# A change to a kernel

A Trainium2 kernel in raw Bass. Each change is traced through the code before it is run; then its result is given, and at the end why.

## The inputs

From the reference program:

~~~python
D_MODEL = 1024
BATCH = 1
SEQ = 256
DEPTH = 2
GRID_W = 64
CTX_LEN = 256
N_HEADS_A = 4
DH_A = 64
DV_A = 2 * DH_A
WIDTH_A = N_HEADS_A * DV_A
N_HEADS_B = 4
DK_B = 64
DV_B = 64
WIDTH_BK = N_HEADS_B * DK_B
WIDTH_B = N_HEADS_B * DV_B
FN_GROUPS = 4
FN_GROUP_DIM = 64
WIDTH_C = FN_GROUPS * FN_GROUP_DIM
MIX_WIDTH = WIDTH_A + WIDTH_B + WIDTH_C
PROJ_SIZES = (WIDTH_A, WIDTH_A, WIDTH_A, WIDTH_BK, WIDTH_BK, WIDTH_BK, WIDTH_B, WIDTH_B, WIDTH_C)
PROJ_WIDTH = 3 * WIDTH_A + 3 * WIDTH_BK + 2 * WIDTH_B + WIDTH_C
D_FF = 2816
CONV_W = 3
Q_BLOCK = 128
CHUNK = 64
ROPE_BASE = 10000.0
EPS = 1e-6
N_MIXERS = 2
CONV_EXPAND = 2
CONV_WIDTH = D_MODEL * CONV_EXPAND
CONV_K = 3
HEAD_DIM = 64
HEADS_PER_GROUP = D_MODEL // HEAD_DIM
DILATED_GROUPS = ((128, 1), (512, 4), (2048, 16))
N_GROUPS = len(DILATED_GROUPS)
ATTN_WIDTH = HEADS_PER_GROUP * HEAD_DIM
QKV_COLS = N_GROUPS * 3 * ATTN_WIDTH
BLOCK = 128
N_BUCKETS = 32
MAX_DISTANCE = 2048
N_CONV_LAYERS = (DEPTH + 1) // 2
def setup_inputs(seed=0):
    out = dict(first_inputs(seed))
    for name, value in second_inputs(seed + 1).items():
        if name != "x":
            out[name + "_2"] = value
    return out
def setup_inputs(seed=0):
    import zlib
    import numpy as np
    out = dict(_drawn_inputs(seed))
    spreads = {}
    factors = {'lam_qk': 4.407,
     'subln_w': 3.04,
     'hgrn_norm_w': 6.316,
     'conv_b': 4.745,
     'attn_norm_2': 2.802,
     'attn_q_gain_2': 6.793,
     'attn_k_gain_2': 6.529}
    for name, (base, spread) in spreads.items():
        noise = np.random.default_rng([zlib.crc32(name.encode()), seed]).standard_normal(out[name].shape)
        drawn = base * np.exp(spread * noise) if base else spread * noise
        out[name] = __import__('jax').numpy.asarray(drawn.astype(out[name].dtype))
    for name, factor in factors.items():
        out[name] = (out[name] * factor).astype(out[name].dtype)
    return out
~~~

## The kernel

This version passes the check below. Parts that the changes do not touch are left out, as marked.

~~~python
import math
from contextlib import ExitStack
import numpy as np
import concourse.bass as bass
from concourse import mybir
F32 = mybir.dt.float32
F32R = mybir.dt.float32r
U8 = mybir.dt.uint8
ALU = mybir.AluOpType
ACT = mybir.ActivationFunctionType
AX = mybir.AxisListType
P = 128
DM = 1024
KT = DM // P
SEQ = 256
NT = 4
# ... lines 17 to 23 left out
NG = 3
NH = 16
LEVELS = 8
BANKS = 8
SLOTS = 3
# ... lines 29 to 34 left out
def scan_matrices():
    u, tau = np.arange(P)[:, None], np.arange(P)[None, :]
    out = np.zeros((P, 2, 9, P), np.float32)
    for level in range(1, LEVELS):
# ... lines 39 to 45 left out
def level_masks():
    s, t = np.arange(P)[:, None], np.arange(P)[None, :]
    out = np.zeros((P, 2, LEVELS, P), np.float32)
    out[:, 0, 0] = out[:, 1, 0] = s == t
    for level in range(1, LEVELS):
# ... lines 51 to 75 left out
def constants():
# ... lines 77 to 79 left out
    scale = 1.0 / math.sqrt(SEQ * 64)
    both = np.concatenate([np.cos(ang), np.sin(ang)], axis=1) * scale
    dft_seq = both.reshape(2, P, 512).transpose(1, 0, 2).reshape(P, -1).astype(np.float32)
# ... lines 83 to 91 left out
    wide = np.concatenate([ident, ident[::-1], sel.reshape(P, -1), means, dft_seq, dft_cos, dft_sin, rotate_matrix(), cos, sin,
# ... lines 93 to 102 left out
    return np.ascontiguousarray(wide), level_masks(), hot, tab
class Signal:
    def __init__(self, sem, keys):
        self.sem = sem
        self.count = {k: i + 1 for i, k in enumerate(keys)}
    def after(self, key):
        return self.count[key]
# ... lines 110 to 112 left out
    def one(self):
        self.n += 1
        return 1
def program(nc, A, wide_c, mask_c, hot_c, tab_c, out):
    ctx = ExitStack()
    def sb(name, cols, dt=F32, rows=P):
        return ctx.enter_context(nc.sbuf_tensor(name, [rows, cols], dt))
    def sem(name):
        return ctx.enter_context(nc.semaphore(name))
    with ctx:
        def at_top(name, cols, dt, above):
            return nc.alloc_sbuf_tensor_at(name, [P, cols], dt, offset=top + 4 * above)
        top = (nc.sbuf_top - 4 * (SLOTS * SLOT + 2 * KT * 512)) // 32 * 32
        ring = at_top("weights", SLOTS * SLOT, F32, 0)
        ring_lo = at_top("weights_low", SLOTS * SLOT, F32R, 0)
        ht_hi = at_top("normed_t_high", KT * 512, F32R, SLOTS * SLOT)
        ht_lo = at_top("normed_t_low", KT * 512, F32R, SLOTS * SLOT + KT * 512)
        ht_r = at_top("mixer_scratch", KT * 512, F32, SLOTS * SLOT)
        ht_b = at_top("mixer_scratch_2", KT * 512, F32, SLOTS * SLOT + KT * 512)
        ring_hi = sb("weights_high", HIGH * SLOT, F32R)
        res = sb("residual", NT * DM)
        arena = sb("arena", 12288)
        mg = sb("merge_and_gates", 6144)
        scr = sb("scratch", 3840)
        wide = sb("wide_consts", 128 * 4 + 128 + 1024 + 256 + 128 + 512 + 2304)
        masks = sb("level_masks_sb", 2 * LEVELS * P, U8)
# ... lines 139 to 142 left out
        ps = ctx.enter_context(nc.psum_tensor("acc", [P, BANKS, 512], F32))
        RES = res[:, :].rearrange("p (t n) -> p t n", t=NT)
# ... lines 145 to 147 left out
        XS = mg[:, 0:4096].rearrange("p (t n) -> p t n", t=NT)
# ... lines 149 to 155 left out
        VA = arena[:, 0:2048].rearrange("p (t n) -> p t n", t=NT)
        GL = arena[:, 2048:4096].rearrange("p (t n) -> p t n", t=NT)
        IH = arena[:, 4096:5120].rearrange("p (t n) -> p t n", t=NT)
        GH = arena[:, 5120:6144].rearrange("p (t n) -> p t n", t=NT)
        UF = arena[:, 6144:7168].rearrange("p (t n) -> p t n", t=NT)
        QA = arena[:, 7168:9216].rearrange("p (h n) -> p h n", h=NH_A)
        KA = arena[:, 9216:11264].rearrange("p (h n) -> p h n", h=NH_A)
        QH = arena[:, 11264:12288].rearrange("p (k n) -> p k n", k=2)
        HF = arena[:, 0:FT * 512].rearrange("p (f n) -> p f n", f=FT)
        YC = arena[:, 0:ET * SEQ].rearrange("p (f n) -> p f n", f=ET)
        QK2 = arena[:, :].rearrange("p (g a h n) -> p g a h n", g=NG, a=2, h=8)
        at = [0]
# ... lines 168 to 173 stand in the diff
        means = part(wide, 128)
        dft_seq = part(wide, 1024).rearrange("p (k n) -> p k n", k=2)
        dft_cos, dft_sin, rot = part(wide, 128), part(wide, 128), part(wide, 128)
        cosT, sinT = part(wide, 256), part(wide, 256)
        m0 = at[0]
        SM = part(wide, 2304).rearrange("p (d l n) -> p d l n", d=2, l=9)
        BIAS = wide[:, m0:m0 + 2304].rearrange("p (b g n) -> p b g n", b=3, g=NG)
        MASK = masks[:, :].rearrange("p (d l n) -> p d l n", d=2, l=LEVELS)
        pos = [0]
        def sm(n):
            return part(small, n, pos)
        ssq, rstd, EPS_COL = sm(4), sm(4), sm(1)
        modt = sm(128).rearrange("p (l m k s) -> p l m k s", l=2, m=4, k=KT)
        csil = sm(16).rearrange("p (s k) -> p s k", s=2)
# ... lines 188 to 204 left out
        KTT = scr[:, 2048:2560].rearrange("p (b q n) -> p b q n", b=2, q=2)
        ACC = scr[:, 2560:3584].rearrange("p (d a h n) -> p d a h n", d=2, a=2, h=2)
        ST = scr[:, 3584:3840].rearrange("p (d q n) -> p d q n", d=2, q=2)
# ... lines 208 to 214 left out
        AT = arena[:, 6144:7168].rearrange("p (b n) -> p b n", b=2)
# ... lines 216 to 218 left out
        cond = cond_t[:, :].rearrange("p (k s) -> p k s", k=KT)
# ... lines 220 to 224 left out
        LG = scr[:, 0:1536].rearrange("p (b g n) -> p b g n", b=2, g=NG)
        E3 = scr[:, 1536:3072].rearrange("p (b n) -> p b n", b=2)
        Y2 = ht_r[:, 0:2048].rearrange("p (t n) -> p t n", t=2)
        YT2 = mg[:, 0:2048].rearrange("p (k n) -> p k n", k=KT)
        hot = res[0:32 + NG, 0:384]
        tabx = res[0:32 + NG, 384:384 + NG * NH]
        vec = res[0:NG * NH, 512:512 + 384]
        vec_d = nc.dram_tensor("bias_rows", [NG * NH, 384], F32, kind="Internal").ap()
        slot_in = [sem(f"slot_in{i}") for i in range(SLOTS)]
        slot_part = sem("slot_read_part_way")
        read_at, parts_read = [], [0]
# ... lines 236 to 241 stand in the diff
        s_wf = sem("fnet_in")
        s_gb = sem("gate_bias_in")
        s_fw = sem("final_weight_in")
        s_vec = sem("bias_rows_out")
        s_hot = sem("hot_in")
        s_bias = [sem(f"bias_in{i}") for i in range(3)]
        s_out = sem("result_out")
        vector_step, scalar_step, pool_step = sem("vector_step"), sem("scalar_step"), sem("pool_step")
        def S(name, keys):
            return Signal(sem(name), keys)
        NORMS = [("n1", 0), ("n2", 0), ("n1", 1), ("n2", 1), ("fn", 0), ("cn", 0), ("an", 0)]
        def norm_tiles(N):
            return range(NT) if N in (("n1", 0), ("n2", 0), ("n1", 1)) else range(2, NT)
        nk = [(N, t) for N in NORMS for t in norm_tiles(N)]
        squared = S("row_squares", nk)
        row_scale = S("row_scale", nk)
        scaled = S("scaled", [k for k in nk if k[0] != ("fn", 0)])
        res_new = S("residual_new", [("w_out", 0), ("w_down", 0), ("w_out", 1), ("w_down", 1), ("final", 0)])
        s_silu, c_ready = sem("silu_of_c"), sem("c_ready")
# ... lines 261 to 320 left out
        col = {"c": column(as_rows(A["c"].rearrange("a n -> (a n)")), 8), "cc": column(as_rows(A["c_ctx"]), 8)}
        for li in range(DEPTH):
            col["b_ada", li] = column(as_rows(A["b_ada"][li, :]), 48)
            col["n1", li] = column(as_rows(A["norm1_w"][li, :]), 8)
            col["n2", li] = column(as_rows(A["norm2_w"][li, :]), 8)
            col["subln", li] = column(A["subln_w"][li:li + 1, :], 1)
            for j in range(3):
                col["cw", li, j] = column(as_rows(A["conv_w"][li, j, :]), 2 * FT)
            col["cb", li] = column(as_rows(A["conv_b"][li, :]), 2 * FT)
        col["cn", 0] = column(as_rows(A["conv_norm_2"][0, :]), 8)
        col["an", 0] = column(as_rows(A["attn_norm_2"][0, :]), 8)
        for j in range(3):
            col["cw2", j] = column(as_rows(A["conv_w_2"][0, j, :]), ET)
        col["gain", 0] = column(A["attn_q_gain_2"][0, :, :], NG, True)
        col["gain", 1] = column(A["attn_k_gain_2"][0, :, :], NG, True)
        NCOL = ncol[0]
        assert NCOL <= 568
        small_ins = [(lam_rows.rearrange("p l a n -> p (l a n)"), A["lam_qk"].rearrange("l a n -> (l a n)").partition_broadcast(P)),
                     (hw.rearrange("p l n -> p (l n)"), A["hgrn_norm_w"].rearrange("l n -> (l n)").partition_broadcast(P))]
        for src, c, r, m, halves in col_loads:
            if halves:
                small_ins += [(rows[r:r + m, c, 0:64], src), (rows[r:r + m, c, 64:128], src)]
            else:
                small_ins.append((rows[r:r + m, c, :], src))
        def pcol(key, j=0):
            return cols[:, col[key] + j:col[key] + j + 1]
        def slot(n, t=None):
            return (ring if t is None else t)[:, (n % SLOTS) * SLOT:(n % SLOTS + 1) * SLOT]
# ... lines 349 to 362 left out
        def owed(N):
            return {"n1": 2 * N[1], "n2": 2, "cn": 2, "an": 2}[N[0]]
# ... lines 365 to 368 left out
        def plan_ada(li, n):
            by_columns(("ada", li, n), A["w_ada"][li, :, :], 256 * n)
# ... lines 371 to 375 left out
        for li in range(DEPTH):
            W = A["w_in"][li, :, :]
# ... lines 378 to 384 left out
            for c in range(2):
                for h in range(2):
                    by_rows(("w_out", li, c, h), A["w_out"][li, :, :], 512 * h, 4, 512 * c)
            for f2 in range(FT // 2):
                for a in range(2):
                    by_columns(("w_up", li, f2, a), A["w_up"][li, :, :], DFF * a + 256 * f2)
                    for lj in fill(("w_up", li), 2 * f2 + a):
                        plan_ada(*lj)
            for c in range(2):
                for r0, nrow in DOWN:
                    by_rows(("w_down", li, c, r0), A["w_down"][li, :, :], P * r0, nrow, 512 * c)
        C_IN = (1, 2, 3, 0)
        for e in range(ET // 2):
            for q in C_IN:
                by_columns(("c_in", e, q), A["conv_w_in_2"][0, :, :], CEXP * q + 256 * e)
        C_OUT = [(4 * i, 4) for i in range(ET // 4)]
        for c in range(2):
            for r0, nrow in C_OUT:
                by_rows(("c_out", c, r0), A["conv_w_out_2"][0, :, :], P * r0, nrow, 512 * c)
        W = A["attn_w_in_2"][0, :, :]
# ... lines 405 to 413 left out
        for c in range(2):
            for h in range(2):
                by_rows(("a_out", c, h), A["attn_w_out_2"][0, :, :], 512 * h, 4, 512 * c)
# ... lines 417 to 421 left out
        for li in range(DEPTH):
# ... lines 423 to 435 left out
        def full_after(key):
            return finished[key]
# ... lines 438 to 468 left out
        block = ctx.enter_context(nc.Block())
        @block.tensor
        def _(pe):
# ... lines 472 to 496 left out
            def release(part_way=None):
                if part_way is None:
# ... lines 499 to 503 left out
            def norm(N):
                first = True
                for k in range(KT):
                    o = open_group((N, k))
                    for t in norm_tiles(N):
                        if first:
                            pe.wait_ge(scaled.sem, scaled.after((N, t)))
                        last = pe.transpose(o[:, cols_of(t)], XS[:, t, k * P:(k + 1) * P], ident)
                    first = False
                    last.then_inc(full, 1)
            def wait_normed(N):
                pe.wait_ge(ht_done.sem, ht_done.after((N, KT - 1)))
            def ada(li, n):
                wh, wl = halves(weights(("ada", li, n)), KT)
                o = open_group(("ada", li, n))
                for k in range(KT):
                    pe.matmul(o[0:4, 0:256], cond[:, k, :], wh[:, k, :], start=(k == 0), stop=False)
                    last = pe.matmul(o[0:4, 0:256], cond[:, k, :], wl[:, k, :], start=False, stop=(k == KT - 1))
                last.then_inc(full, 1)
                release()
            def ada_spread(li, n):
# ... lines 525 to 530 left out
                else:
                    o = open_group(("mc", li, n))
# ... lines 533 to 543 left out
            def tok_out(key_of, name, tiles, n_of, c_of=cols_of):
                outs = {}
                for h in range(2):
                    wh, wl = halves(weights((*name, h)), 4)
                    for t in tiles:
# ... lines 549 to 558 left out
            def w_in(li):
                live = range(NT) if li == 0 else range(2, NT)
                xcols = slice(0, 512) if li == 0 else slice(256, 512)
                wait_normed(("n1", li))
                n = 0
                def after():
                    for lj in fill(("w_in", li), n):
                        ada(*lj)
                    for lj in spread(("w_in", li), n):
                        ada_spread(*lj)
                for name, cs in (("qa", xcols), ("ka", slice(0, 512))):
                    for h in range(2):
                        w = weights(("w_in", li, name, h))
                        for m in range(2):
                            t_out((name, li, 2 * h + m), w, m, cs)
# ... lines 574 to 579 stand in the diff
                        o = open_group(("rot", name, li, h))
                        pe.matmul(o[:, 0:256], rot, X[:, h, 256:512], start=True, stop=True).then_inc(full, 1)
                for name in ("va", "ihgh"):
                    for _ in tok_out(lambda t: (name, li, t), ("w_in", li, name), range(NT),
                                     lambda t: 256 if name == "ihgh" and t not in live else 512):
                        after()
                        n += 1
                w = weights(("w_in", li, "qh", 0))
                for p in range(2):
                    t_out(("qh", li, p), w, p, xcols)
                release()
                after()
# ... lines 592 to 798 left out
            def ffn(li):
                xcols = slice(0, 512) if li == 0 else slice(256, 512)
                live = range(NT) if li == 0 else range(2, NT)
                norm(("n2", li))
                wait_normed(("n2", li))
                for f2 in range(FT // 2):
                    for a in range(2):
                        w = weights(("w_up", li, f2, a))
                        for j in range(2):
                            t_out(("u", li, 2 * f2 + j, a), w, j, xcols)
                        release()
                        for lj in fill(("w_up", li), 2 * f2 + a):
                            ada(*lj)
# ... lines 812 to 818 stand in the diff
                o = open_group(("cols", c))
                pe.transpose(o[:, 0:n], rows[0:n, c, :], ident[0:n, 0:n]).then_inc(full, 1)
            pe.wait_ge(c_ready, 1)
            for n in range(9):
                for lj in fill("start", n):
                    ada(*lj)
                for lj in spread("start", n):
                    ada_spread(*lj)
            for li in range(DEPTH):
                norm(("n1", li))
                w_in(li)
                fourier(li)
# ... lines 831 to 834 left out
            norm(("cn", 0))
# ... lines 836 to 846 left out
            norm(("an", 0))
# ... lines 848 to 918 left out
                        last = pe.matmul(o[:, 0:64], E3[:, u % 2, c:c + P], V2[:, g, kt, h * 64:(h + 1) * 64],
                                         start=(j == 0), stop=(j == len(blocks) - 1))
                    last.then_inc(full, 1)
            for u in range(U - 8, U):
                pe.wait_ge(*taken_after(("o2", u)))
            for k in range(KT):
                o = open_group(("yT", k))
                for t in range(2):
                    last = pe.matmul(o[:, t * P:(t + 1) * P], Y2[:, t, k * P:(k + 1) * P], flip, start=True, stop=True)
                last.then_inc(full, 1)
            rows_twice(("a_out",), (2, 3), cols_of)
# ... lines 930 to 942 stand in the diff
                sp.dma_start(slot(n)[:, 0:k * m].rearrange("p (k n) -> p k n", k=k), src).then_inc(slot_in[n % SLOTS], 16)
            for c in range(2):
                for t in range(2):
                    sp.wait_ge(*taken_after(("a_out", c, 2 + t)))
                    sp.dma_start(out[0, t * P:(t + 1) * P, c * 512:(c + 1) * 512],
                                 RES[:, 2 + t, c * 512:(c + 1) * 512]).then_inc(s_out, 16)
            sp.wait_ge(s_out, 64)
        @block.gpsimd
        def _(pool):
            line = Line()
            def root(dst, mean):
                pool.tensor_scalar(dst, mean, EPS, None, ALU.add).then_inc(pool_step, line.one())
                pool.wait_ge(pool_step, line.n)
                return pool.tensor_tensor(dst, dst, minus_half[:, 0:mean.shape[1]], ALU.pow)
            def pow_norm(N):
                for t in norm_tiles(N):
                    pool.wait_ge(squared.sem, squared.after((N, t)))
# ... lines 960 to 979 left out
            def gate_bias(li, g):
                row = A["b_ada"][li, (2 + 3 * g) * DM:(3 + 3 * g) * DM]
# ... lines 982 to 987 left out
            pool.dma_start(wf, A["w_fnet"][0, :, :].rearrange("(f p) n -> p f n", p=P)).then_inc(s_wf, 16)
            for li in range(DEPTH):
                pow_norm(("n1", li))
# ... lines 991 to 995 left out
                if li == 0:
                    gate_bias(1, 0)
                    pool.dma_start(lb_rows, A["lb_param"].rearrange("l d n -> l (d n)").partition_broadcast(P)).then_inc(s_lb, 16)
                    pool.dma_start(wf, A["w_fnet"][1, :, :].rearrange("(f p) n -> p f n", p=P)).then_inc(s_wf, 16)
            pool.dma_start(GB[:, 0, :], A["final_norm_w"].partition_broadcast(P)).then_inc(s_fw, 16)
            pow_norm(("fn", 0))
            pool.dma_start(hot, hot_c).then_inc(s_hot, 16)
            pool.dma_start(tabx[0:32, :], A["rel_bias_2"]).then_inc(s_hot, 16)
            pool.dma_start(tabx[32:32 + NG, :], tab_c).then_inc(s_hot, 16)
            pow_norm(("cn", 0))
            pool.wait_ge(*taken_after("vec"))
            pool.dma_start(vec_d, vec).then_inc(s_vec, 16)
            pool.wait_ge(s_vec, 16)
            pow_norm(("an", 0))
            for h in range(NH):
                if h >= 3:
                    pool.wait_ge(b_max.sem, b_max.after((h - 3, 1)))
                src = bass.AP(tensor=vec_d.tensor, offset=h * 384, ap=[[1, P], [NH * 384, NG], [1, 256]])
                pool.dma_start(BIAS[:, h % 3, :, :], src).then_inc(s_bias[h % 3], 16)
            for b in range(3):
                pool.wait_ge(s_bias[b], 16 * len(range(b, NH, 3)))
# ... lines 1017 to 1022 stand in the diff
                act.activation(dst, bank(key, n), ACT.Copy).then_inc(taken_of(key), 1)
            next_slot = [0]
            def split_next():
                n = next_slot[0]
                if n == len(plan):
                    return
                next_slot[0] += 1
                used = plan[n][1].shape[1] * plan[n][1].shape[2]
                act.wait_ge(slot_in[n % SLOTS], 16 * (n // SLOTS + 1))
# ... lines 1032 to 1039 stand in the diff
                    elif N == ("an", 0):
                        act.wait_ge(*taken_after(("c_out", 1, 3)))
                        act.wait_ge(*taken_after(("c_out", 0, 3)))
# ... lines 1043 to 1052 stand in the diff
                    act.wait_ge(full, full_after((N, k)))
                    if k >= 2:
                        act.wait_ge(ht_done.sem, ht_done.after((N, k - 2)))
                    x, v = bank((N, k)), n_t[:, k % 2, :]
                    if N[0] in ("n1", "n2"):
                        m = 0 if N[0] == "n1" else 2
                        if 0 in norm_tiles(N):
                            act.activation(v[:, 0:256], x[:, 0:256], ACT.Identity, scale=nscale[:, k, 1:2],
                                           bias=modt[:, N[1], m, k, 1:2]).then_inc(scalar_step, line.one())
                        act.activation(v[:, 256:512], x[:, 256:512], ACT.Identity, scale=nscale[:, k, 0:1],
                                       bias=modt[:, N[1], m, k, 0:1]).then_inc(taken_of((N, k)), 1)
                    else:
                        act.activation(v[:, 256:512], x[:, 256:512], ACT.Copy, scale=pcol(N, k)).then_inc(taken_of((N, k)), 1)
                for n in range(owed(N)):
                    split_next()
# ... lines 1068 to 1071 left out
            def w_in(li):
                lo = 0 if li == 0 else 256
                if li:
                    act.wait_ge(lb_abs, 1)
                    act.activation(lb_rows[:, 1, :], lb_rows[:, 0, :], ACT.Abs).then_inc(scalar_step, line.one())
                    act.wait_ge(scalar_step, line.n)
                    act.activation(lb_rows[:, 1, :], lb_rows[:, 1, :], ACT.Exp, scale=-1.0).then_inc(scalar_step, line.one())
                    act.wait_ge(scalar_step, line.n)
                    act.activation(lb_rows[:, 1, :], lb_rows[:, 1, :], ACT.Ln, bias=1.0).then_inc(lb_exp, 1)
                for n, (name, h, _) in enumerate(W_IN):
                    if name in ("qa", "ka"):
                        X, l0 = (QA, lo) if name == "qa" else (KA, 0)
# ... lines 1084 to 1089 stand in the diff
                        for t in range(NT):
                            key = ("ihgh", li, t)
                            act.wait_ge(full, full_after(key))
                            if li == 0 or t >= 2:
                                act.activation(GH[:, t, :], bank(key)[:, 256:512], ACT.Silu).then_inc(scalar_step, line.one())
                            act.activation(IH[:, t, :], bank(key)[:, 0:256], ACT.Copy).then_inc(taken_of(key), 1)
                    elif name == "qh":
                        for p in range(2):
                            evict(("qh", li, p), QH[:, p, lo:512], 512 - lo)
                    elif name == "uf":
                        for t in (range(NT) if li == 0 else range(2, NT)):
                            evict(("uf", li, t), UF[:, t, :], 256)
# ... lines 1102 to 1110 left out
                for t in range(NT):
                    act.activation(SP[:, t, :], SP[:, t, :], ACT.Exp, scale=-1.0).then_inc(scalar_step, line.one())
# ... lines 1113 to 1115 left out
                if li:
# ... lines 1117 to 1120 left out
                    for t in range(NT):
                        act.activation(BG[:, t, :], BG[:, t, :], ACT.Exp, scale=-1.0).then_inc(scalar_step, line.one())
# ... lines 1123 to 1173 left out
            def attention(li):
# ... lines 1175 to 1177 left out
                for st in range(U + 3):
                    if st < U:
# ... lines 1180 to 1187 left out
                        for c in range(2):
                            ins = act.activation(E2[:, u % 2, c, 0:n], bank(("s", li, u, c), n), ACT.Exp, scale=0.125,
# ... lines 1190 to 1198 left out
                    if 0 <= st - 2 < U:
# ... lines 1200 to 1206 left out
                        act.activation(ON[:, u % 2, :], bank(("av", li, u), P), ACT.Square,
                                       scale=1.0 / math.sqrt(128.0), accum_out=ossq[:, b]).then_inc(o_sq.sem, 1)
                    if 0 <= st - 3 < U:
# ... lines 1210 to 1212 left out
                        act.activation(MT[:, h, cols_of(t)], bank(("oT", li, u), P), ACT.Copy,
                                                           scale=pcol(("subln", li))).then_inc(taken_of(("oT", li, u)), 1)
                    yield
            def split_rows(X, key, n, r0, nrow, lo, last_read=None):
                b = 4 * (n % 2)
                if n == 0 and last_read is not None:
# ... lines 1219 to 1222 left out
            def ffn(li):
                norm(("n2", li))
# ... lines 1225 to 1231 left out
                for f2 in range(FT // 2):
                    for a in range(2):
                        for j in range(2):
# ... lines 1235 to 1239 left out
                            act.activation(FC[:, j, a, 0:w], bank(key, w), ACT.Identity, scale=pcol(("cw", li, 1), a * FT + f),
# ... lines 1241 to 1255 left out
                    part_rows(n)
                    split_next()
            for c in range((NCOL + P - 1) // P):
                n = min(P, NCOL - c * P)
                evict(("cols", c), cols[:, c * P:c * P + n], n)
            act.wait_ge(*taken_after(("cols", 0)))
            act.activation(csil.rearrange("p s k -> p (s k)"), cols[:, 0:16], ACT.Silu).then_inc(s_silu, 1)
            act.wait_ge(lam_sum, 2 * DEPTH)
            act.activation(lam2, lam2, ACT.Exp).then_inc(lam_exp, 1)
            for n in range(HIGH):
                split_next()
# ... lines 1267 to 1272 stand in the diff
                fourier(li)
                weave(hgrn(li), attention(li), mixer_steps(li))
                merge_rec(li)
                act.wait_ge(*taken_after(("oT", li, len(att_units(li)) - 1)))
                for n, r0 in enumerate((0, 4)):
                    lo = 0 if li == 0 else 256
                    split_rows(MT[:, :, lo:512], ("w_out", li, 0, r0), n, r0, 4, lo)
                for n in range(2):
                    split_next()
                ffn(li)
            norm(("fn", 0))
            norm(("cn", 0))
# ... lines 1285 to 1304 left out
            norm(("an", 0))
            pend = []
            def scales_of(four):
# ... lines 1308 to 1313 left out
                for key in four:
                    n = QKEYS.index(key)
                    act.wait_ge(*taken_after(("ms", key)))
                    act.activation(RQ[:, n % 4, :], RQ[:, n % 4, :], ACT.Exp, scale=-0.5).then_inc(q_rs.sem, 1)
            for g, a, j in A_IN:
# ... lines 1319 to 1324 left out
                elif a < 2:
# ... lines 1326 to 1330 left out
                    act.activation(SQ[:, n % 2, :], bank(("qk", key)), ACT.Square, scale=0.125).then_inc(q_sq.sem, 1)
# ... lines 1332 to 1367 left out
        def _(dve):
            line = Line()
            next_slot = [0]
            def split_next():
                n = next_slot[0]
                if n == len(plan):
                    return
                next_slot[0] += 1
                used = plan[n][1].shape[1] * plan[n][1].shape[2]
                dve.wait_ge(hi_in.sem, hi_in.after(split_keys[n]))
                dve.tensor_tensor(slot(n, ring_lo)[:, 0:used], slot(n)[:, 0:used], hi_slot(n)[:, 0:used], ALU.subtract).then_inc(lo_in.sem, 1)
            def norm(N):
                m = {"n1": 0, "n2": 2}.get(N[0])
                if m is not None:
                    dve.tensor_scalar(nscale, modt[:, N[1], m + 1, :, :], 1.0, None, ALU.add).then_inc(vector_step, line.one())
                    dve.wait_ge(vector_step, line.n)
                    w8 = cols[:, col[N]:col[N] + 8].unsqueeze(2).to_broadcast([P, KT, 2])
                    dve.tensor_tensor(nscale, nscale, w8, ALU.mult).then_inc(vector_step, line.one())
# ... lines 1386 to 1391 stand in the diff
                        done = vector_step if t == 2 else res_new.sem
                        dve.scalar_tensor_tensor(RES[:, t, :], RES[:, t, :], rstd[:, t:t + 1], GB[:, 0, :],
                                                 ALU.mult, ALU.mult).then_inc(done, line.one() if t == 2 else 1)
                    else:
                        dve.tensor_scalar(XS[:, t, :], RES[:, t, :], rstd[:, t:t + 1], None, ALU.mult).then_inc(scaled.sem, 1)
                if N == ("fn", 0):
                    return
                lo = 0 if 0 in norm_tiles(N) else 256
                for k in range(KT):
                    v = n_t[:, k % 2, lo:512]
                    dve.wait_ge(*taken_after((N, k)))
                    dve.tensor_copy(HH[:, k, lo:512], v).then_inc(vector_step, line.one())
                    dve.wait_ge(vector_step, line.n)
                    dve.tensor_tensor(HL[:, k, lo:512], v, HH[:, k, lo:512], ALU.subtract).then_inc(ht_done.sem, 1)
                for n in range(owed(N)):
                    split_next()
            seen_gb = [0]
            def ada(li, n):
# ... lines 1410 to 1419 left out
                else:
                    m = {0: 0, 1: 1, 3: 2, 4: 3}[sec]
                    key = ("mc", li, n)
# ... lines 1423 to 1426 left out
                                      ALU.add).then_inc(taken_of(key), 1)
                    dve.wait_ge(*taken_after(key))
            def w_in(li):
                if li:
                    dve.wait_ge(s_lb, 16)
                    dve.tensor_tensor(lb_rows[:, 0, :], lb_rows[:, 1, :], lb_rows[:, 0, :], ALU.subtract).then_inc(lb_abs, 1)
                    dve.wait_ge(lb_exp, 1)
                    dve.scalar_tensor_tensor(lb_rows[:, 1, :], lb_rows[:, 0, :], 0.0, lb_rows[:, 1, :], ALU.min,
                                             ALU.subtract).then_inc(vector_step, line.one())
                    dve.wait_ge(vector_step, line.n)
                    dve.tensor_tensor(lb_rows[:, 0, :], lb_rows[:, 1, :], lb_rows[:, 0, :], ALU.subtract).then_inc(vector_step, line.one())
                    dve.wait_ge(vector_step, line.n)
# ... lines 1439 to 1444 stand in the diff
                                key = ("rot", name2, li, hd)
                                dve.wait_ge(full, full_after(key))
                                b = hd % 2
                                dve.tensor_tensor(rope_t[:, b, :], bank(key, 256), sinT, ALU.mult).then_inc(vector_step, line.one())
                                dve.tensor_tensor(X[:, hd, 256:512], X[:, hd, 256:512], cosT, ALU.mult).then_inc(vector_step, line.one())
                                dve.wait_ge(vector_step, line.n)
                                dve.tensor_tensor(X[:, hd, 256:512], X[:, hd, 256:512], rope_t[:, b, :], ALU.add).then_inc(taken_of(key), 1)
                    if n < len(W_IN) - 1:
                        for _ in range(2):
                            split_next()
                for lj in spread(("w_in", li), len(W_IN)):
                    ada(*lj)
                dve.wait_ge(full, full_after(("zz", li, NT - 1)))
                for t in range(NT):
# ... lines 1459 to 1462 left out
                    dve.scalar_tensor_tensor(GL[:, t, :], z, 0.0, SP[:, t, :], ALU.min,
                                             ALU.subtract).then_inc(done, line.one() if li else 1)
                    if li:
# ... lines 1466 to 1468 left out
                        dve.tensor_tensor(BG[:, t, :], GL[:, t, :], lb_rows[:, 1, :], ALU.subtract).then_inc(b_gap.sem, 1)
                    else:
                        dve.wait_ge(g_ready.sem, g_ready.after((li, t)))
                    dve.tensor_tensor(KTOK[:, t, :], GL[:, t, :], z, ALU.subtract).then_inc(taken_of(key), 1)
# ... lines 1473 to 1481 left out
            def hgrn(li):
                un = units(li)
                def gates(i):
                    d, t = un[i]
                    b = i % 2
                    if is_full(li, i):
# ... lines 1488 to 1498 left out
                        for level in range(1, LEVELS):
                            B = level_block(level)
                            for hf in range(2):
                                src = q if hf == 1 - d else KTT[:, b, :, :]
                                for p in range(2):
                                    x = XE[b][:, p, level - 1, :].rearrange("p (m h n) -> p m h n", h=2, n=B)[:, :, hf, :]
                                    y = src[:, p, :].rearrange("p (m h n) -> p m h n", h=2, n=B)[:, :, hf, :]
# ... lines 1506 to 1512 left out
                def apply(i):
# ... lines 1514 to 1533 left out
                    if is_full(li, i):
                        for par in range(2):
# ... lines 1536 to 1538 left out
                            src = bank(key, P).rearrange("p (q n) -> p q n", q=2)
                            if (d, t) in ((0, 0), (1, 1), (0, 2), (1, 3)):
                                dve.tensor_copy(o, src).then_inc(taken_of(key), 1)
                            else:
                                dve.tensor_tensor(o, src, o, ALU.add).then_inc(taken_of(key), 1)
                    if i < 6:
                        key = ("SU", li, i)
                        dve.wait_ge(full, full_after(key))
                        for p in range(2):
                            for hh in range(2):
                                r = slice(64 * hh, 64 * hh + 64)
                                dst = ST[r, d, p, :]
                                new = bank(key)[r, p * P + hh * 64:p * P + hh * 64 + 64]
                                if i < 2:
                                    ins = dve.tensor_copy(dst, new)
                                else:
                                    ins = dve.scalar_tensor_tensor(dst, dst, SE[r, b, 256 + p:257 + p], new, ALU.mult, ALU.add)
# ... lines 1556 to 1560 left out
                dve.wait_ge(s_mask, 1)
# ... lines 1562 to 1633 left out
            def add_out(name, live, c, gated, signal=None):
                for i, t in enumerate(live):
                    key = (*name, c, t)
                    dve.wait_ge(full, full_after(key))
                    r = RES[:, t, c * 512:(c + 1) * 512]
# ... lines 1639 to 1646 left out
                    if signal is not None and t == NT - 1:
# ... lines 1648 to 1650 left out
            def split_rows(X, key, n, r0, nrow, lo):
# ... lines 1652 to 1654 left out
                dve.tensor_tensor(HL[:, b:b + nrow, c], X[:, r0:r0 + nrow, :], HH[:, b:b + nrow, c], ALU.subtract).then_inc(part_lo.sem, 1)
            def ffn(li):
                norm(("n2", li))
# ... lines 1658 to 1685 left out
                            split_next()
                    if 2 * f2 + 2 == FT:
                        for n in range(2):
                            part_rows(n)
                    for j in range(2):
                        f = 2 * f2 + j
                        dve.wait_ge(f_exp.sem, f_exp.after((li, f)))
                        dve.tensor_tensor(HF[:, f, lo:512], FC[:, j, 2, 0:w], FC[:, j, 1, 0:w], ALU.mult).then_inc(f_out.sem, 1)
                split_next()
                for n in range(2, 2 * len(DOWN)):
                    part_rows(n)
                    split_next()
# ... lines 1698 to 1705 stand in the diff
                for a in range(2):
                    dve.tensor_tensor_reduce(out=lam_tmp, in0=lam_rows[:, li, 2 * a, :], in1=lam_rows[:, li, 2 * a + 1, :],
# ... lines 1708 to 1713 stand in the diff
            for li in range(DEPTH):
                dve.tensor_tensor(neglam[:, li:li + 1], lam2[:, li, 1:2], lam2[:, li, 0:1], ALU.subtract).then_inc(vector_step, line.one())
                dve.wait_ge(vector_step, line.n)
# ... lines 1717 to 1727 stand in the diff
                for lj in spread("start", n):
                    ada(*lj)
            for li in range(DEPTH):
                norm(("n1", li))
                w_in(li)
                weave(hgrn(li), attention(li), mixer_steps(li), combine(li))
                live = range(NT) if li == 0 else range(2, NT)
                lo = 0 if li == 0 else 256
                for n, r0 in enumerate((0, 4)):
                    split_rows(MT[:, :, lo:512], ("w_out", li, 0, r0), n, r0, 4, lo)
                for n in range(2):
# ... lines 1739 to 1742 left out
            norm(("fn", 0))
            norm(("cn", 0))
# ... lines 1745 to 1777 left out
            norm(("an", 0))
# ... lines 1779 to 1783 left out
            def scale(four):
# ... lines 1785 to 1788 left out
            for g, a, j in A_IN:
                if g != "z" and a < 2:
# ... lines 1791 to 1796 left out
                    if len(pend) == 5:
                        scale(pend[:4])
                        pend = pend[4:]
                elif a == 2 and j == 0:
                    scale(pend)
# ... lines 1802 to 1804 left out
            for st in range(len(BU) + 2):
                if st < len(BU):
# ... lines 1807 to 1814 left out
                    for part_, gs in enumerate(((0, 1), (2,))):
# ... lines 1816 to 1818 left out
                        src = bank(key).rearrange("p (g n) -> p g n", g=2)[:, 0:ng, 0:n]
                        dve.scalar_tensor_tensor(LG[:, b, g0:g0 + ng, 0:n], src, 0.125,
# ... lines 1821 to 1856 left out
_INS = ["x", "c", "ctx", "c_ctx", "w_ada", "b_ada", "norm1_w", "norm2_w", "w_in", "lam_qk", "subln_w", "lb_param",
# ... lines 1858 to 1860 left out
def kernel(**inputs):
# ... lines 1862 to 1872 left out
    for name, a in zip(("wide", "masks", "hot", "tab"), constants()):
# ... lines 1874 to 1879 left out
~~~

## The check

Each version is built for the chip and then run in the instruction-level simulator with its race detector on. The run must end, and the outputs must be finite and agree with the reference within bounds. A version can fail by a data race, a semaphore race, a deadlock, NaN or inf, wrong values, a read of memory that it has not written, or a refusal by the build. The simulator fills memory that was never written with NaN and refuses most reads of bytes that still belong to an earlier tile. The race detector takes semaphore waits and drains, with what follows from them, as order. Queue order serves between TensorE's matmuls and transposes, except in the row-tile case below; on another engine it does not order a compute instruction's write after an earlier compute instruction's read, whatever the distance. It also counts as data races, when nothing orders them, two engines on one PSUM bank and 32-partition quadrant, reads included; two matmuls from different row tiles of one tiling mode into one bank and quadrant; and two Pool instructions in which different Q7 cores both read or both write the same 16 partitions, the cores being counted from each operand's start partition. A wait on an engine's compute instruction covers its earlier compute instructions. Most reads of SBUF or PSUM bytes last written under another tensor's name are refused, padding included.

## Change 1, to the kernel above

~~~diff
--- before.py
+++ after.py
@@ -168,6 +168,7 @@
         def part(t, n, pos=at):
             pos[0] += n
             return t[:, pos[0] - n:pos[0]]
+        FIRST = 4 * 128
         ident = part(wide, 128)
         flip = part(wide, 128)
         sel = part(wide, 256).rearrange("p (s n) -> p s n", s=2)
@@ -236,6 +237,7 @@
         full = sem("psum_full")
         taken = [sem(f"psum_taken{i}") for i in range(BANKS)]
         s_in, s_const = sem("residual_in"), sem("constants_in")
+        s_first = sem("first_constants_in")
         s_small, s_eps, s_mask = sem("small_in"), sem("eps_ready"), sem("masks_ready")
         s_half = sem("minus_half_ready")
         s_lb = sem("bounds_in")
@@ -574,6 +576,8 @@
                         release()
                         after()
                         n += 1
+                if li == 0:
+                    pe.wait_ge(s_const, 32)
                 for name, X in (("qa", QA), ("ka", KA)):
                     for h in range(NH_A):
                         pe.wait_ge(*taken_after((name, li, h)))
@@ -812,7 +816,7 @@
                         for lj in spread(("w_up", li), 2 * f2 + a):
                             ada_spread(*lj)
                 rows_out(("w_down", li), DOWN, live, cols_of, FT)
-            pe.wait_ge(s_const, 32)
+            pe.wait_ge(s_first, 16)
             pe.wait_ge(s_small, 16 * len(small_ins))
             for c in range((NCOL + P - 1) // P):
                 n = min(P, NCOL - c * P)
@@ -930,13 +934,16 @@
             assert read[0] == len(plan)
         @block.sync
         def _(sp):
-            sp.dma_start(wide[:, :], wide_c).then_inc(s_const, 16)
-            sp.dma_start(arena[:, 0:2 * LEVELS * P], mask_c).then_inc(s_const, 16)
-            for dst, src in small_ins:
+            sp.dma_start(wide[:, 0:FIRST], wide_c[:, 0:FIRST]).then_inc(s_first, 16)
+            for dst, src in small_ins[0::2]:
                 sp.dma_start(dst, src).then_inc(s_small, 16)
-            sp.dma_start(RES[:, 0:2, :], A["ctx"].rearrange("a (t p) n -> p (a t) n", p=P)).then_inc(s_in, 16)
-            sp.dma_start(RES[:, 2:4, :], A["x"].rearrange("a (t p) n -> p (a t) n", p=P)).then_inc(s_in, 16)
             for n, (key, src) in enumerate(plan):
+                if n == SLOTS:
+                    sp.dma_start(RES[:, 0:2, :], A["ctx"].rearrange("a (t p) n -> p (a t) n", p=P)).then_inc(s_in, 16)
+                    sp.dma_start(RES[:, 2:4, :], A["x"].rearrange("a (t p) n -> p (a t) n", p=P)).then_inc(s_in, 16)
+                if n == 11:
+                    sp.dma_start(wide[:, FIRST:], wide_c[:, FIRST:]).then_inc(s_const, 16)
+                    sp.dma_start(arena[:, 0:2 * LEVELS * P], mask_c).then_inc(s_const, 16)
                 if n >= SLOTS:
                     sp.wait_ge(*read_at[n - SLOTS])
                 _, k, m = src.shape
@@ -1017,6 +1024,8 @@
         @block.scalar
         def _(act):
             line = Line()
+            for dst, src in small_ins[1::2]:
+                act.dma_start(dst, src).then_inc(s_small, 16)
             act.wait_ge(s_eps, 1)
             def evict(key, dst, n):
                 act.wait_ge(full, full_after(key))
@@ -1032,8 +1041,8 @@
                 if n >= HIGH:
                     act.wait_ge(*read_at[n - HIGH])
                 act.activation(hi_slot(n)[:, 0:used], slot(n)[:, 0:used], ACT.Copy).then_inc(hi_in.sem, 1)
-            def norm(N):
-                for t in norm_tiles(N):
+            def squares(N, tiles=None):
+                for t in norm_tiles(N) if tiles is None else tiles:
                     if N == ("n1", 0):
                         if t == 0:
                             act.wait_ge(s_in, 32)
@@ -1043,10 +1052,13 @@
                     elif t == norm_tiles(N)[0]:
                         act.wait_ge(res_new.sem, res_new.after({("n2", 0): ("w_out", 0), ("n1", 1): ("w_down", 0), ("n2", 1): ("w_out", 1),
                                            ("fn", 0): ("w_down", 1), ("cn", 0): ("final", 0)}[N]))
-                    if N == ("n1", 0) and t == NT - 1:
-                        act.wait_ge(full, full_after(("mc", 0, 7)))
-                    act.activation(XS[:, t, :], RES[:, t, :], ACT.Square, scale=1.0 / 32.0,
+                    if t == NT - 1:
+                        act.wait_ge(squared.sem, squared.after((N, t - 1)))
+                    act.activation(XS[:, min(t, 2), :], RES[:, t, :], ACT.Square, scale=1.0 / 32.0,
                                    accum_out=ssq[:, t:t + 1]).then_inc(squared.sem, 1)
+            def norm(N):
+                if N != ("n1", 0):
+                    squares(N)
                 if N == ("fn", 0):
                     return
                 for k in range(KT):
@@ -1084,6 +1096,8 @@
                         for m in range(2):
                             evict((name, li, 2 * h + m), X[:, 2 * h + m, l0:512], 512 - l0)
                     elif name == "va" and h:
+                        if li == 0:
+                            act.wait_ge(s_mask, 1)
                         for t in range(NT):
                             evict(("va", li, t), VA[:, t, :], 512)
                     elif name == "ihgh" and h:
@@ -1267,6 +1281,8 @@
             for n in range(8):
                 ada(0, n)
                 split_next()
+                if n >= 4:
+                    squares(("n1", 0), [n - 4])
             for li in range(DEPTH):
                 norm(("n1", li))
                 w_in(li)
@@ -1386,6 +1402,8 @@
                     dve.wait_ge(vector_step, line.n)
                 for t in norm_tiles(N):
                     dve.wait_ge(row_scale.sem, row_scale.after((N, t)))
+                    if N == ("n1", 0) and t == 2:
+                        dve.wait_ge(squared.sem, squared.after((N, NT - 1)))
                     if N == ("fn", 0):
                         if t == 2:
                             dve.wait_ge(s_fw, 16)
@@ -1439,6 +1457,9 @@
                 for n, (name, h, _) in enumerate(W_IN):
                     for lj in spread(("w_in", li), n):
                         ada(*lj)
+                    if n == 3 and li == 0:
+                        dve.wait_ge(s_const, 32)
+                        dve.tensor_copy(masks[:, :], arena[:, 0:2 * LEVELS * P]).then_inc(s_mask, 1)
                     if n == 3:
                         for name2, X in (("qa", QA), ("ka", KA)):
                             for hd in range(NH_A):
@@ -1698,8 +1719,6 @@
                     if n == len(DOWN) + 2:
                         add_out(("w_down", li), live, 0, True)
                 add_out(("w_down", li), live, 1, True, res_new)
-            dve.wait_ge(s_const, 32)
-            dve.tensor_copy(masks[:, :], arena[:, 0:2 * LEVELS * P]).then_inc(s_mask, 1)
             dve.memset(EPS_COL, EPS).then_inc(s_eps, 1)
             dve.wait_ge(s_small, 16 * len(small_ins))
             for li in range(DEPTH):
@@ -1708,6 +1727,11 @@
                                              scale=1.0, scalar=0.0, op0=ALU.mult, op1=ALU.add,
                                              accum_out=lam2[:, li, a:a + 1]).then_inc(lam_sum, 1)
                     dve.wait_ge(lam_sum, 2 * li + a + 1)
+            both = csil.rearrange("p s k -> p k s")
+            dve.wait_ge(s_silu, 1)
+            dve.tensor_copy(cond[:, :, 0:2], both).then_inc(vector_step, line.one())
+            dve.wait_ge(vector_step, line.n)
+            dve.tensor_tensor(cond[:, :, 2:4], both, cond[:, :, 0:2], ALU.subtract).then_inc(c_ready, 1)
             for n in range(HIGH):
                 split_next()
             dve.wait_ge(lam_exp, 1)
@@ -1717,11 +1741,6 @@
                 dve.tensor_scalar(neglam[:, li:li + 1], neglam[:, li:li + 1], -(0.8 - 0.6 * math.exp(-0.3 * li)), None, ALU.add).then_inc(vector_step, line.one())
             for c in range((NCOL + P - 1) // P):
                 dve.wait_ge(*taken_after(("cols", c)))
-            both = csil.rearrange("p s k -> p k s")
-            dve.wait_ge(s_silu, 1)
-            dve.tensor_copy(cond[:, :, 0:2], both).then_inc(vector_step, line.one())
-            dve.wait_ge(vector_step, line.n)
-            dve.tensor_tensor(cond[:, :, 2:4], both, cond[:, :, 0:2], ALU.subtract).then_inc(c_ready, 1)
             for n in range(9):
                 for lj in fill("start", n):
                     split_next()
~~~

### Trace

1. Hunks in diff order.
 - `FIRST = 4 * 128`: splits `wide` at column 512.
 - New semaphore `s_first`.
 - PE `w_in`: for li 0, `pe.wait_ge(s_const, 32)` before the rot matmuls.
 - PE start: waits `s_first` 16 instead of `s_const` 32.
 - SP: `wide[:, 0:FIRST]` first, even-numbered `small_ins`; RES loads at n == 3; rest of `wide` and the mask staging in `arena[:, 0:2048]` at n == 11.
 - ACT: issues odd-numbered `small_ins`.
 - ACT: `norm` split into `squares` and `norm`; wait for ("mc", 0, 7) removed; Square output goes to `XS[:, min(t, 2), :]`; new wait on `squared`.
 - ACT `w_in`: `s_mask` wait before evicting VA, li 0.
 - ACT start: `squares(("n1", 0), [n - 4])` in the ada loop.
 - DVE `norm`: for ("n1", 0), t == 2, waits `squared` of tile 3.
 - DVE `w_in`: mask copy at n == 3, li 0; removed from the start.
 - DVE start: building of `cond` moved before the splits.

2. Does the first piece of `wide` cover what PE reads before the new `s_const` wait? `ident` takes 0:128, `flip` 128:256, `sel` 256:512, so 512 columns are covered. The column transposes read `ident`; the ("n1", 0) transposes also use `ident`. `rot` lies past 512 and is read just after `pe.wait_ge(s_const, 32)`. `means`, `dft_seq` and `SM` lie past 512 too; PE uses in `fourier` and later follow that wait. DVE reads `sinT` and `cosT` in the n == 3 block, after `dve.wait_ge(s_const, 32)` just above it. Closed for the printed readers.

3. `s_small`: ACT and SP together issue every element of `small_ins`, each +16. Both waiters ask for `16 * len(small_ins)`, the full total, so no partial count can satisfy them. The ACT issues precede `act.wait_ge(s_eps, 1)`, and DVE's memset for `s_eps` waits on nothing. `s_first` has one DMA and 16; `s_const` has two and 32; `s_in` has two and 32. Closed.

4. Can SP stall before a load that something needs? At n == 3 both RES DMAs are issued before `sp.wait_ge(*read_at[0])`. At n == 11 the constants are issued before the wait on `read_at[8]`; the last wait passed is `read_at[7]`. Those are early weight reads, ahead of the PE wait on `s_const`, which stands after the va-preceding qa and ka tiles. ACT's `squares` at n == 4 needs `s_in` 32, whose DMAs depend only on SP reaching n == 3. No cycle.

5. Mask staging. `arena[:, 0:2048]` is exactly VA. DVE copies it into `masks` at n == 3 of `w_in` and raises `s_mask`; ACT evicts VA only after `act.wait_ge(s_mask, 1)`. GL starts at 2048, so it is apart. DVE's copy waits only on `s_const`, and the ACT wait comes after the qa and ka evictions, so the rot work that DVE does next can proceed. The hgrn wait on `s_mask` is still met. Closed.

6. `cond` moved. DVE waits `s_silu`; ACT raises it after the column evictions, before its own `lam_sum` wait. DVE has already issued the lambda sums by then. PE needs `s_first` and `s_small` for the columns, neither behind DVE. DVE copies, waits `vector_step`, subtracts into `cond[:, :, 2:4]` with `c_ready`. `line` numbering follows program order at build, so counts stay consistent. DVE still waits for every ("cols", c) before its ada work. No cycle and no early read.

7. Early squares for ("n1", 0). ACT runs n = 4, 5, 6, 7 with tiles 0, 1, 2, 3; outputs go to XS 0, 1, 2, 2. The dropped wait on ("mc", 0, 7) guarded the write to XS[:, 3]; ACT no longer writes that tile. DVE writes it in `norm`, after its ada work, where each ("mc", ...) result is taken from PSUM. Tile 3's Square overwrites XS[:, 2], last written by tile 2's Square, behind `act.wait_ge(squared.sem, squared.after((N, t - 1)))`. Before DVE writes the scaled tile 2, it waits `squared.after((N, NT - 1))`. Ordered for this norm.

8. Is the same true of the other norms? `squares(N)` is called by `norm(N)` for every N except ("n1", 0), and the output index `min(t, 2)` has no condition on N. Take N = ("n2", 0), tiles 0 to 3:
 - ACT, t = 2: Square writes XS[:, 2], increments `squared`.
 - ACT, t = 3: waits `squared.after((N, 2))`, then Square writes XS[:, 2] again.
 - Pool: `pool.wait_ge(squared.sem, squared.after((N, t)))` in a loop over t; for t = 2 it needs only tile 2's Square.
 - DVE, t = 2: `dve.wait_ge(row_scale.sem, row_scale.after((N, 2)))`, then `tensor_scalar(XS[:, 2, :], RES[:, 2, :], rstd...)` writes XS[:, 2].
 The new guard reads `if N == ("n1", 0) and t == 2`, so DVE skips it here.

9. Could something else order ACT's tile 3 Square before DVE's tile 2 write? The `res_new` wait stands ahead of ACT's first tile only and orders earlier residual writes. Both the ACT Square for t = 3 and the Pool root for t = 2 start from the same event, `squared` of tile 2. The body of `pow_norm` is partly left out; its printed head is per tile, and `row_scale` has one key per tile. On the printed lines, `row_scale` of tile 2 does not include `squared` of tile 3. In the passing code the Square for tile 3 went to XS[:, 3], whose DVE write waited for tile 3's own `row_scale`; that link does not reach tile 2.

10. What follows: ACT and DVE both write the 1024 columns of XS[:, 2] with no order between them. If the Square lands later, squares replace scaled values as well, and PE's transpose reads XS[:, 2] after `scaled` of tile 2, also unordered with the Square. The race detector needs only the missing order. The same holds for ("n1", 1), ("n2", 1), ("cn", 0) and ("an", 0), whose tiles are 2 and 3. ("fn", 0) writes RES instead, so it is spared.

11. Legality: the new operands are ordinary slices of existing tensors; DMAs are issued from SP and ACT without cast, as the Trainium skill's DMA page permits. No build fault appears.

12. Weighing. Start-up, constants and masks close. The fault is the unguarded reuse of XS[:, 2], first met in ("n2", 0): ACT's Square of tile 3 against DVE's scaled write of tile 2. It is missing order on every schedule, so the detector should report it before values are compared. The remaining doubt is the left-out body of `pow_norm`. The forecast is a data race.

Verdict before the run: it fails with a data race (chance of passing: 10 in 100).

### Result

The version failed with a data race.

~~~text
RaceCondition: Single-core race (core 0)
WRITE(merge_and_gates) without proper synchronization with prior op WRITE(merge_and_gates) which is Activation instruction #276, but this WRITE is only synchronized with Activation instructions through #275.
Prior Instruction I-13389 : ACT Activation wait:S[row_squares]>=7 out=[dt.float32@merge_and_gates_set+2048:[[6144, 128], [1, 1024]], dt.float32@small_set+3:[[364, 128], [1, 1]]] in=[dt.float32@residual_set+3072:[[4096, 128], [1, 1024]], 0, 0.03125, 0] func=ActivationFunctionType.Square  update:S[row_squares]++1
Current Instruction I-16649 : DVE TensorScalarPtr wait:S[row_scale]>=7 out=[dt.float32@merge_and_gates_set+2048:[[6144, 128], [1, 1024]]] in=[dt.float32@residual_set+2048:[[4096, 128], [1, 1024]], dt.float32@small_set+6:[[364, 128], [1, 1]]] op0=AluOpType.mult reverse0=False op1=AluOpType.bypass reverse1=False apply_transpose=False is_tensor_scalar_addr=False is_scalar_tensor_tensor=False is_tensor_tensor_scan=False negate_second_output=False  update:S[scaled]++1
~~~

## Trying a fix

Step 8 found it: `row_squares` 5 to 8 belong to ("n2", 0). ACT #276 is tile 3's Square, issued behind `squared` 7, and the DVE write waits only `row_scale` 7, tile 2. The guard must serve every norm.

~~~diff
--- before.py
+++ after.py
@@ -1403,5 +1403,5 @@
                 for t in norm_tiles(N):
                     dve.wait_ge(row_scale.sem, row_scale.after((N, t)))
-                    if N == ("n1", 0) and t == 2:
+                    if t == 2:
                         dve.wait_ge(squared.sem, squared.after((N, NT - 1)))
                     if N == ("fn", 0):
~~~

Every norm includes tiles 2 and 3, so each DVE write of XS[:, 2] now follows tile 3's Square. That Square waits for tile 2's Square, not for `scaled`, and DVE waits for tile 3's `row_scale` next anyway, so no cycle appears. For ("fn", 0) the wait is spare and its key exists. The remaining risk is a second fault behind the first, in the late constants or a later use of `mg`; it weighs little. Chance of passing: 88 in 100.

The patched version passed the check.

The pass confirms that dropping the norm condition from DVE's guard closes the race; the patched version was not run on a chip. It is a cure and keeps the change. In every norm but ("n1", 0), where the guard stood already, it gives up the overlap of DVE's tile 2 write with ACT's Square of tile 3; ("fn", 0), which writes `RES`, did not need it. Limiting `min(t, 2)` to ("n1", 0) is another place to mend.

## Why change 1 failed

The deciding rule is the check's: only semaphore waits and drains, and what follows from them, order two engines. The original kernel wrote each Square to `XS[:, t, :]`, and DVE's write of that tile waited through its own `row_scale` for that same Square. A chip is exposed too: the Trainium skill's architecture page calls unsynchronised access by independent engines a real hazard, and a late Square would replace scaled values. Change 1 was not run on a chip.

The trace in hindsight. The forecast was right. Step 8 decided it, by setting the unconditional `min(t, 2)` against a guard limited to ("n1", 0); step 9 found no path through `row_scale`.

One detail of step 10 is false: it gives the tiles of ("n1", 1) as 2 and 3, but `norm_tiles` gives that norm all four. Tiles 2 and 3 are among them, so the same race holds there and the forecast is untouched.

Step 7's reason for the dropped ("mc", 0, 7) wait rested on left-out lines. Step 9 rested on the left-out body of `pow_norm`, a doubt the message settles: `row_scale` of tile 2 does not bring the Square of tile 3 with it. The patched version passes with the start-up, constant and mask changes unaltered, which bears out what steps 2 to 7 conclude, for the simulator.

To carry over. When a helper shared by several phases is changed to reuse one scratch place for two tiles, check that some order covers every phase in which another engine then reads or writes that place, by following the consumer's semaphore count back to the last writer of that place.
